# A change to a kernel

A Trainium2 kernel in Tile. Each change is traced through the code before it is run; then its result is given, and at the end why.

## The inputs

From the reference program:

~~~python
D_MODEL = 2048
BATCH = 1
SEQ = 256
DEPTH = 1
SB_HEADS = 8
SB_HEAD_DIM = 128
SB_WIDTH = SB_HEADS * SB_HEAD_DIM
SB_BLOCK = 128
SSD_D_INNER = 2048
SSD_HEAD_DIM = 64
SSD_HEADS = SSD_D_INNER // SSD_HEAD_DIM
SSD_GROUPS = 8
SSD_HEADS_PER_GROUP = SSD_HEADS // SSD_GROUPS
SSD_STATE = 128
SSD_CONV = 4
SSD_CHUNK = 256
SSD_CONV_CH = SSD_D_INNER + 2 * SSD_GROUPS * SSD_STATE
MEM_LEN = 256
MEM_HEADS = 4
MEM_HEAD_DIM = 256
MEM_WIDTH = MEM_HEADS * MEM_HEAD_DIM
N_BRANCHES = 3
NORM_EPS = 1e-6
IN_SPLITS = (SB_WIDTH, SB_WIDTH, SB_WIDTH, SB_WIDTH,
             SSD_D_INNER, SSD_CONV_CH, SSD_HEADS,
             MEM_WIDTH, MEM_WIDTH,
             N_BRANCHES * D_MODEL)
IN_WIDTH = sum(IN_SPLITS)
kernel_name = 'hybrid_stickbreak_ssd_memory_gated'
_drawn_inputs = setup_inputs
def setup_inputs(seed: int = 0) -> dict:
    key = jax.random.key(seed)
    ks = jax.random.split(key, 20)
    def dense(k, fan_in, fan_out):
        return jax.random.normal(k, (DEPTH, fan_in, fan_out), jnp.float32) * fan_in ** -0.5
    def gain(k, dim):
        return 1.0 + 0.02 * jax.random.normal(k, (DEPTH, dim), jnp.float32)
    dt0 = jnp.exp(jax.random.uniform(ks[8], (DEPTH, SSD_HEADS), jnp.float32,
                                     float(np.log(1e-3)), float(np.log(1e-1))))
    dt_bias = dt0 + jnp.log(-jnp.expm1(-dt0))
    a_log = jnp.log(jax.random.uniform(ks[9], (DEPTH, SSD_HEADS), jnp.float32, 1.0, 16.0))
    return {
        'x': jax.random.normal(ks[0], (BATCH, SEQ, D_MODEL), jnp.float32),
        'mem': jax.random.normal(ks[1], (BATCH, MEM_LEN, D_MODEL), jnp.float32),
        'norm_w': gain(ks[2], D_MODEL),
        'mem_norm_w': gain(ks[3], D_MODEL),
        'w_in': dense(ks[4], D_MODEL, IN_WIDTH),
        'b_gate': 0.01 * jax.random.normal(ks[5], (DEPTH, N_BRANCHES * D_MODEL), jnp.float32),
        'conv_w': jax.random.normal(ks[6], (DEPTH, SSD_CONV, SSD_CONV_CH), jnp.float32) * SSD_CONV ** -0.5,
        'conv_b': 0.01 * jax.random.normal(ks[7], (DEPTH, SSD_CONV_CH), jnp.float32),
        'dt_bias': dt_bias,
        'a_log': a_log,
        'd_skip': 1.0 + 0.1 * jax.random.normal(ks[10], (DEPTH, SSD_HEADS), jnp.float32),
        'ssd_norm_w': gain(ks[11], SSD_D_INNER),
        'w_mem_kv': dense(ks[12], D_MODEL, 2 * MEM_WIDTH),
        'w_branch_sb': dense(ks[13], SB_WIDTH, D_MODEL),
        'w_branch_ssd': dense(ks[14], SSD_D_INNER, D_MODEL),
        'w_branch_mem': dense(ks[15], MEM_WIDTH, D_MODEL),
        'w_out': dense(ks[16], D_MODEL, D_MODEL),
        'final_norm_w': 1.0 + 0.02 * jax.random.normal(ks[17], (D_MODEL,), jnp.float32),
    }
def setup_inputs(seed=0):
    import zlib
    import numpy as np
    out = dict(_drawn_inputs(seed))
    spreads = {}
    factors = {'norm_w': 3.555,
     'mem_norm_w': 8.0,
     'b_gate': 26.698,
     'conv_b': 58.076,
     'ssd_norm_w': 48.512,
     'final_norm_w': 8.01,
     'd_skip': 8.0}
    for name, (base, spread) in spreads.items():
        noise = np.random.default_rng([zlib.crc32(name.encode()), seed]).standard_normal(out[name].shape)
        drawn = base * np.exp(spread * noise) if base else spread * noise
        out[name] = __import__('jax').numpy.asarray(drawn.astype(out[name].dtype))
    for name, factor in factors.items():
        out[name] = (out[name] * factor).astype(out[name].dtype)
    return out
~~~

## The kernel

This version passes the check below. Parts that the changes do not touch are left out, as marked.

~~~python
import math
from collections import deque
from contextlib import ExitStack
import concourse.bass as bass
import concourse.tile as tile
from concourse import mybir
from concourse.masks import make_identity
from concourse._compat import with_exitstack
F32 = mybir.dt.float32
F32R = mybir.dt.float32r
AF = mybir.ActivationFunctionType
ALU = mybir.AluOpType
AX = mybir.AxisListType
P = 128
D = 2048
T = 256
NKT = D // P
GW = 512
KC = 2
EPS = 1e-6
RAWB = 4
NEG = -1.0e30
SB_HEADS = 8
MEM_HEADS = 4
SSD_GROUPS = 8
SSD_HEADS = 32
C_SBQ, C_SBK, C_SBV, C_SBZ = 0, 1024, 2048, 3072
C_SSDZ, C_XBC, C_DT = 4096, 6144, 10240
C_MEMQ, C_MEMZ, C_GATE = 10272, 11296, 12320
@with_exitstack
def trunk_kernel(
    ctx: ExitStack,
    tc: tile.TileContext,
    x, mem, norm_w, mem_norm_w, w_in, b_gate, conv_w, conv_b, dt_bias, a_log,
    d_skip, ssd_norm_w, w_mem_kv, w_branch_sb, w_branch_ssd, w_branch_mem,
    w_out, final_norm_w, out,
):
    nc = tc.nc
    const = ctx.enter_context(tc.tile_pool(name="const", bufs=1))
    big = ctx.enter_context(tc.tile_pool(name="big", bufs=16))
    stage = ctx.enter_context(tc.tile_pool(name="stage", bufs=3))
    tmp = ctx.enter_context(tc.tile_pool(name="tmp", bufs=2))
    sm = ctx.enter_context(tc.tile_pool(name="sm", bufs=4))
    dram = ctx.enter_context(tc.tile_pool(name="dram", bufs=1, space=bass.MemoryType.DRAM))
    psA = ctx.enter_context(tc.tile_pool(name="psA", bufs=4, space=bass.MemoryType.PSUM))
    psB = ctx.enter_context(tc.tile_pool(name="psB", bufs=4, space=bass.MemoryType.PSUM))
    cnt = [0]
    def nm(s):
        cnt[0] += 1
        return f"{s}_{cnt[0]}"
    def slot(shape, dt=F32, n="slot"):
        return big.tile(shape, dt, tag="slot", name=nm(n))
    def t4(shape, n="t4"):
        return tmp.tile(shape, F32, tag="t4", name=nm(n), bufs=3)
    def ta(shape, n):
        return tmp.tile(shape, F32, tag="ta", name=nm(n), bufs=3)
    def tb(shape, n):
        return tmp.tile(shape, F32, tag="tb", name=nm(n), bufs=4)
    def tq(shape, n):
        return tmp.tile(shape, F32, tag="tq", name=nm(n), bufs=2)
    def small(shape, n="small"):
        return sm.tile(shape, F32, tag="small", name=nm(n), bufs=12)
# ... lines 63 to 73 stand in the diff
    ones = const.tile([P, P], F32, name="ones")
# ... lines 75 to 87 stand in the diff
    lower = const.tile([P, P], F32, name="lower")
    nc.gpsimd.affine_select(out=lower, in_=ones, compare_op=ALU.is_ge, fill=0.0,
                            base=0, pattern=[[1, P]], channel_multiplier=-1)
    smask = const.tile([P, 3, P], F32, name="smask")
    nc.gpsimd.memset(smask, 0.0)
    for i in (0, 2):
        nc.gpsimd.affine_select(out=smask[:, i], in_=smask[:, 1], compare_op=ALU.is_gt,
                                fill=NEG, base=0, pattern=[[1, P]], channel_multiplier=-1)
    dmask = const.tile([P, P], F32, name="dmask")
    nc.gpsimd.affine_select(out=dmask, in_=smask[:, 1], compare_op=ALU.is_ge,
                            fill=NEG, base=0, pattern=[[1, P]], channel_multiplier=-1)
    hrow = const.tile([P, 3, SSD_HEADS], F32, name="hrow")
    for i, v in enumerate((dt_bias, a_log, d_skip)):
        nc.scalar.dma_start(hrow[:, i], v.partition_broadcast(P))
# ... lines 102 to 108 stand in the diff
        m = small([P, k], "ms")
        nc.gpsimd.tensor_scalar(m, ss, 1.0 / n, EPS, ALU.mult, ALU.add)
        nc.gpsimd.tensor_tensor(dst, m, mhalf[:, 0:k], ALU.pow)
    def split(hi, lo, src, scale=None):
        h32 = hi.bitcast(F32)
        if scale is None:
            nc.scalar.activation(hi, src, AF.Copy)
            nc.vector.tensor_tensor(lo, src, h32, ALU.subtract)
        else:
            nc.scalar.activation(hi, src, AF.Copy, scale=scale)
            nc.vector.scalar_tensor_tensor(lo, src, scale, h32, ALU.mult, ALU.subtract)
    class Cols:
        def __init__(self, nk, n):
            self.hi = [slot([P, 8, T], F32R, n + "h") for _ in range(nk // 8)]
# ... lines 123 to 184 stand in the diff
                nc.scalar.activation(dst[:, t, c0:c0 + GW], acc[t], AF.Copy,
                                     scale=scales[:, t:t + 1])
# ... lines 187 to 196 stand in the diff
        for j in range(2):
            for t in range(2):
                nc.tensor.transpose(ps[:, j, t * P:(t + 1) * P],
                                    rows[t][:, (k0 + j) * P:(k0 + j + 1) * P], ident)
# ... lines 201 to 215 stand in the diff
    xrows, xload = load_rows(x, "xrows")
    ss_m = const.tile([P, 2, 4], F32, name="ss_m")
    ss_x = const.tile([P, 2, 4], F32, name="ss_x")
# ... lines 219 to 260 stand in the diff
        for t in range(2):
            for d in range(2):
                nc.tensor.matmul(lg[:, t], qM[:, 2 * h + d, t * P:(t + 1) * P],
                                 kT[:, 2 * h + d], start=(d == 0), stop=(d == 1))
        yield
        mx = small([P, 2], "mx")
        nc.vector.tensor_reduce(mx, lg, AX.X, ALU.max)
        nmx = small([P, 2], "nmx")
# ... lines 269 to 279 stand in the diff
            for t in range(2):
                nc.tensor.transpose(pp[:, m, t * P:(t + 1) * P], pr[:, t, m * P:(m + 1) * P],
                                    ident)
        pT = tb([P, 2, T], "mpT")
# ... lines 284 to 329 stand in the diff
        nc.vector.tensor_tensor(z, r, r, ALU.mult)
        nc.vector.tensor_scalar(po, z, 2.0 / 19.0, 2.0 / 17.0, ALU.mult, ALU.add)
# ... lines 332 to 355 stand in the diff
        nc.tensor.matmul(lg[:, 0:256], kS[:, h, 0:P], qS[:, h], start=True, stop=True)
        nc.tensor.matmul(lg[:, 256:384], kS[:, h, P:T], qS[:, h, P:T], start=True, stop=True)
        yield
        lm = ta([P, 3 * P], "lm")
# ... lines 360 to 367 stand in the diff
        cu = bank([P, 3 * P], "scu")
        nc.tensor.matmul(cu[:, 0:128], upper, sp[:, 0:128], start=True, stop=True)
        nc.tensor.matmul(cu[:, 128:256], upper, sp[:, 128:256], start=True, stop=False)
        nc.tensor.matmul(cu[:, 128:256], ones, sp[:, 256:384], start=False, stop=True)
# ... lines 372 to 396 stand in the diff
            for t in range(2):
                nc.scalar.activation(zD[t][:, c0:c0 + GW], acc[t], AF.Copy,
                                     scale=rs_x[:, t:t + 1])
        return evac
# ... lines 401 to 443 stand in the diff
        xp = bank([P, 2, T], "xp")
        for b in range(2):
            i = 2 * g + b
            for t in range(2):
                nc.tensor.transpose(xp[:, t, b * P:(b + 1) * P],
                                    cT[i // 8][:, i % 8, t * P:(t + 1) * P], ident)
        acb = []
        for j in range(2):
            a = ta([P, 2, T], "acb")
            nc.sync.dma_start(a, acT[4 * g + 2 * j:4 * g + 2 * j + 2].partition_broadcast(P))
            acb.append(a)
        yield
        xn = tb([P, 2, T], "xn")
        nc.scalar.activation(xn, xp, AF.Copy)
        xs = tb([P, 2, T], "xs")
        xn4 = xn.rearrange("p t (h c) -> p t h c", c=64)
        for t in range(2):
            nc.gpsimd.tensor_tensor(xs.rearrange("p t (h c) -> p t h c", c=64)[:, t], xn4[:, t],
                                    dts[:, t, heads].unsqueeze(2).to_broadcast([P, 4, 64]),
                                    ALU.mult)
            nc.gpsimd.tensor_tensor(xn4[:, t], xn4[:, t],
                                    drow[:, heads].unsqueeze(2).to_broadcast([P, 4, 64]),
                                    ALU.mult)
        cb = bank([P, 3 * P], "cb")
        bT, cTT = cT[2], cT[3]
        nc.tensor.matmul(cb[:, 0:256], bT[:, g, 0:P], cTT[:, g], start=True, stop=True)
        nc.tensor.matmul(cb[:, 256:384], bT[:, g, P:T], cTT[:, g, P:T], start=True, stop=True)
        yield
        y = bank([P, 2, T], "y")
        for j in range(2):
            d = t4([P, 2, 3 * P], "dec")
            a = acb[j]
            am = tq([P, 2, T], "am")
            a4 = a.rearrange("p h (q t) -> p (h q) t", t=P)
            nc.gpsimd.tensor_tensor(am.rearrange("p h (q t) -> p (h q) t", t=P), a4,
                                    dmask.unsqueeze(1).to_broadcast([P, 4, P]), ALU.add)
            for e in range(2):
                hd = 4 * g + 2 * j + e
                n0, n1 = nac[:, 0, hd:hd + 1], nac[:, 1, hd:hd + 1]
                nc.scalar.activation(d[:, e, 0:P], am[:, e, 0:P], AF.Exp, bias=n0)
                nc.scalar.activation(d[:, e, P:T], a[:, e, P:T], AF.Exp, bias=n0)
                nc.scalar.activation(d[:, e, T:T + P], am[:, e, P:T], AF.Exp, bias=n1)
            nc.vector.tensor_tensor(d, d, cb.unsqueeze(1).to_broadcast([P, 2, 3 * P]), ALU.mult)
            yield
            for e in range(2):
                xc = slice((2 * j + e) * 64, (2 * j + e + 1) * 64)
                nc.tensor.matmul(y[:, 0, xc], d[:, e, 0:P], xs[:, 0, xc], start=True, stop=True)
                nc.tensor.matmul(y[:, 1, xc], d[:, e, P:T], xs[:, 0, xc], start=True, stop=False)
                nc.tensor.matmul(y[:, 1, xc], d[:, e, T:T + P], xs[:, 1, xc], start=False,
                                 stop=True)
            yield
        nc.vector.tensor_tensor(xn, y, xn, ALU.add)
        ss = small([P, 2], "gss")
        for t in range(2):
            nc.gpsimd.tensor_tensor(xn[:, t], xn[:, t], zD[t][:, cs], ALU.mult)
            nc.scalar.activation(xs[:, t], xn[:, t], AF.Square, accum_out=ss[:, t:t + 1])
        rs = small([P, 2], "grs")
        rsqrt_mean(rs, ss, T, 2)
# ... lines 502 to 521 stand in the diff
        def evac(acc):
            for t in range(2):
                nc.vector.scalar_tensor_tensor(sig[:, t], acc[t], rs_x[:, t:t + 1], gb,
                                               ALU.mult, ALU.add)
            nc.scalar.activation(sig, sig, AF.Sigmoid)
        return evac
    def branch_evac(br, g, sig):
        cs = slice(g * GW, (g + 1) * GW)
        def evac(acc):
            for t in range(2):
                if br == 0:
                    nc.vector.tensor_tensor(merged[t][:, cs], acc[t], sig[:, t], ALU.mult)
                else:
                    nc.vector.tensor_tensor(sig[:, t], acc[t], sig[:, t], ALU.mult)
# ... lines 536 to 551 stand in the diff
        if br == 2:
# ... lines 553 to 570 stand in the diff
    ssy = const.tile([P, 2, 4], F32, name="ssy")
    def out_half(t, g, acc, xr):
        cs = slice(g * GW, (g + 1) * GW)
        nc.vector.tensor_tensor(yo[t][:, cs], acc, xr, ALU.add)
        junk = tq([P, GW], "junk")
        nc.scalar.activation(junk, yo[t][:, cs], AF.Square, accum_out=ssy[:, t, g:g + 1])
        if g < 3:
            nc.gpsimd.tensor_tensor(yo[t][:, cs], yo[t][:, cs], fw[:, cs], ALU.mult)
    def x_chunk(g):
        xr = t4([P, 2, GW], "xr")
        nc.scalar.dma_start(
            xr, x[:, g * GW:(g + 1) * GW].rearrange("(t p) n -> p t n", p=P))
        return xr
    def out_evac(g):
        xr = x_chunk(g)
        def evac(acc):
            for t in range(2):
                out_half(t, g, acc[t], xr[:, t])
        return evac
    for g in range(3):
        gemm(mT[0], NKT, w_out, g * GW, out_evac(g))
    g = 3
    xr = x_chunk(g)
    his, los = [], []
    for k0 in range(0, NKT, KC):
        if k0 % 4 == 0:
            his.append(slot([P, 4, GW], F32R, "wlh"))
            los.append(slot([P, 4, GW], F32R, "wll"))
        raw = load_chunk(w_out, g * GW, GW, k0, KC)
        split(his[-1][:, k0 % 4:k0 % 4 + KC], los[-1][:, k0 % 4:k0 % 4 + KC], raw)
    for t in range(2):
        acc = psA.tile([P, GW], F32, tag="acc", name=nm("acc"))
        tt = slice(t * P, (t + 1) * P)
        for kt in range(NKT):
            lh, ll = mT[0].at(kt)
            wh, wl = his[kt // 4][:, kt % 4], los[kt // 4][:, kt % 4]
            nc.tensor.matmul(acc, lh[:, tt], wh, start=(kt == 0), stop=False)
            nc.tensor.matmul(acc, lh[:, tt], wl, start=False, stop=False)
            nc.tensor.matmul(acc, ll[:, tt], wh, start=False, stop=(kt == NKT - 1))
        out_half(t, g, acc, xr[:, t])
        s1 = small([P, 1], "fs")
        nc.vector.tensor_reduce(s1, ssy[:, t], AX.X, ALU.add)
        rs = small([P, 1], "frs")
        rsqrt_mean(rs, s1, D, 1)
        for q in (3, 0, 1, 2):
            cs = slice(q * GW, (q + 1) * GW)
            if q == 3:
                nc.vector.scalar_tensor_tensor(yo[t][:, cs], yo[t][:, cs], rs, fw[:, cs],
                                               ALU.mult, ALU.mult)
            elif q == 1:
                nc.vector.tensor_scalar(yo[t][:, cs], yo[t][:, cs], rs, None, ALU.mult)
            else:
                nc.scalar.activation(yo[t][:, cs], yo[t][:, cs], AF.Copy, scale=rs)
            eng = nc.sync if q % 2 else nc.scalar
            eng.dma_start(out[t * P:(t + 1) * P, cs], yo[t][:, cs])
_INS = ['x', 'mem', 'norm_w', 'mem_norm_w', 'w_in', 'b_gate', 'conv_w', 'conv_b', 'dt_bias',
        'a_log', 'd_skip', 'ssd_norm_w', 'w_mem_kv', 'w_branch_sb', 'w_branch_ssd',
        'w_branch_mem', 'w_out', 'final_norm_w']
_OUT = ((T, D), 'float32')
def kernel(**inputs):
    import numpy as _np
    import concourse.bacc as _bacc
    from concourse.bass_utils import run_bass_kernel_spmd as _run
    nc = _bacc.Bacc("TRN2", target_bir_lowering=False, num_devices=1)
    arrays, args = {}, []
    for name in _INS:
        a = _np.ascontiguousarray(inputs[name])
        if name != 'final_norm_w':
            a = a.reshape(a.shape[1:])
        arrays[f"in_{name}_dram"] = a
        args.append(nc.dram_tensor(f"in_{name}_dram", a.shape, mybir.dt.from_np(a.dtype),
# ... lines 642 to 646 left out
    return r.results[0]["out_0_dram"].reshape(1, T, D)
~~~

## The check

Each version is built for the chip and then run in the instruction-level simulator with its race detector on. The run must end, and the outputs must be finite and agree with the reference within bounds. A version can fail by a data race, a semaphore race, a deadlock, NaN or inf, wrong values, a read of memory that it has not written, or a refusal by the build. The simulator fills memory that was never written with NaN and refuses most reads of bytes that still belong to an earlier tile. Tile gives a tile its slot at its first write; tiles of one tag take their slots in the order in which the code first writes them, while other ready work may be reordered; a deadlock over slots is found when the kernel is built.

## Change 1, to the kernel above

~~~diff
--- before.py
+++ after.py
@@ -63,11 +63,12 @@
     def bank(shape, n="bank"):
         return psB.tile(shape, F32, tag="bank", name=nm(n))
     vrows_a = tb([P, P], "vrows_a")
-    vrows_b = tb([80, P], "vrows_b")
-    nc.scalar.dma_start(vrows_b[0:16], mem_norm_w.rearrange("(r c) -> r c", c=P))
-    nc.scalar.dma_start(vrows_b[16:32], norm_w.rearrange("(r c) -> r c", c=P))
-    nc.scalar.dma_start(vrows_b[32:48], ssd_norm_w.rearrange("(r c) -> r c", c=P))
-    nc.scalar.dma_start(vrows_b[48:80], conv_b.rearrange("(r c) -> r c", c=P))
+    vrows_b = tb([64, P], "vrows_b")
+    vrows_m = tb([16, P], "vrows_m")
+    nc.scalar.dma_start(vrows_m, mem_norm_w.rearrange("(r c) -> r c", c=P))
+    nc.scalar.dma_start(vrows_b[0:16], norm_w.rearrange("(r c) -> r c", c=P))
+    nc.scalar.dma_start(vrows_b[16:32], ssd_norm_w.rearrange("(r c) -> r c", c=P))
+    nc.scalar.dma_start(vrows_b[32:64], conv_b.rearrange("(r c) -> r c", c=P))
     nc.scalar.dma_start(vrows_a, conv_w.rearrange("j (r c) -> (j r) c", c=P))
     ident = const.tile([P, P], F32, name="ident")
     make_identity(nc, ident)
@@ -75,13 +76,13 @@
     nc.gpsimd.memset(ones, 1.0)
     mhalf = const.tile([P, 8], F32, name="mhalf")
     nc.gpsimd.memset(mhalf, -0.5)
-    vecs = const.tile([P, 80], F32, name="vecs")
+    memw = const.tile([P, 16], F32, name="memw")
+    vecs = const.tile([P, 64], F32, name="vecs")
     convw = const.tile([P, 4, 32], F32, name="convw")
-    vp = bank([P, 512], "vp")
-    nc.tensor.transpose(vp[:, 0:80], vrows_b, ident[0:80, 0:80])
-    nc.vector.tensor_copy(vecs, vp[:, 0:80])
-    memw, normw = vecs[:, 0:16], vecs[:, 16:32]
-    ssdw, convb = vecs[:, 32:48], vecs[:, 48:80]
+    normw, ssdw, convb = vecs[:, 0:16], vecs[:, 16:32], vecs[:, 32:64]
+    vp = bank([P, 16], "vp")
+    nc.tensor.transpose(vp, vrows_m, ident[0:16, 0:16])
+    nc.vector.tensor_copy(memw, vp)
     upper = const.tile([P, P], F32, name="upper")
     nc.gpsimd.affine_select(out=upper, in_=ones, compare_op=ALU.is_gt, fill=0.0,
                             base=0, pattern=[[-1, P]], channel_multiplier=1)
@@ -102,7 +103,9 @@
     dtb, arow, drow = hrow[:, 0], hrow[:, 1], hrow[:, 2]
     rs_mem = const.tile([P, 2], F32, name="rs_mem")
     rs_x = const.tile([P, 2], F32, name="rs_x")
-    rs_q = const.tile([P, 2], F32, name="rs_q")
+    rbc_m = const.tile([P, T], F32, name="rbc_m")
+    rbc_x = const.tile([P, T], F32, name="rbc_x")
+    rbc_q = const.tile([P, T], F32, name="rbc_q")
     dts = const.tile([P, 2, SSD_HEADS], F32, name="dts")
     nac = const.tile([P, 2, SSD_HEADS], F32, name="nac")
     def rsqrt_mean(dst, ss, n, k):
@@ -123,62 +126,77 @@
             self.lo = [slot([P, 8, T], F32R, n + "l") for _ in range(nk // 8)]
         def at(self, kt):
             return self.hi[kt // 8][:, kt % 8], self.lo[kt // 8][:, kt % 8]
-    background = deque()
-    def pump(n=1):
-        for _ in range(n):
-            if not background:
+    lanes = [deque(), deque()]
+    post = deque()
+    turn = [0]
+    def advance(lane):
+        while lane:
+            try:
+                next(lane[0])
                 return
-            g = background.popleft()
-            try:
-                next(g)
-                background.insert(min(1, len(background)), g)
             except StopIteration:
-                pass
+                lane.popleft()
+    def pump():
+        turn[0] += 1
+        if post:
+            post.popleft()()
+        advance(lanes[turn[0] % 2])
     def drain():
-        while background:
+        while lanes[0] or lanes[1] or post:
             pump()
     def load_chunk(w, c0, width, k0, kc):
         raw = stage.tile([P, kc, width], F32, tag="raw", name=nm("raw"), bufs=RAWB)
         nc.sync.dma_start(
             raw, w[k0 * P:(k0 + kc) * P, c0:c0 + width].rearrange("(k p) n -> p k n", p=P))
         return raw
-    def gemm(lhs, nk, w, c0, evac, width=GW, kc=KC, before=None, pumps=1):
+    def gemm(lhs, nk, w, c0, evac, cols=False, before=None, pumps=True):
         acc = [psA.tile([P, GW], F32, tag="acc", name=nm("acc")) for _ in range(2)]
-        for k0 in range(0, nk, kc):
+        for k0 in range(0, nk, KC):
             if before is not None:
                 before(k0)
-            raw = load_chunk(w, c0, width, k0, kc)
-            wh = stage.tile([P, kc, width], F32R, tag="wh", name=nm("wh"))
-            wl = stage.tile([P, kc, width], F32R, tag="wl", name=nm("wl"))
+            raw = load_chunk(w, c0, GW, k0, KC)
+            wh = stage.tile([P, KC, GW], F32R, tag="wh", name=nm("wh"))
+            wl = stage.tile([P, KC, GW], F32R, tag="wl", name=nm("wl"))
             split(wh, wl, raw)
-            for j in range(kc):
+            for j in range(KC):
                 kt = k0 + j
                 lh, ll = lhs.at(kt)
+                first, last = kt == 0, kt == nk - 1
+                if cols:
+                    for b in range(4):
+                        a = acc[b // 2][:, (b % 2) * T:(b % 2 + 1) * T]
+                        bs = slice(b * P, (b + 1) * P)
+                        nc.tensor.matmul(a, wh[:, j, bs], lh, start=first and b % 2 == 0,
+                                         stop=False, skip_group_check=True)
+                        nc.tensor.matmul(a, wh[:, j, bs], ll, start=False, stop=False,
+                                         skip_group_check=True)
+                        nc.tensor.matmul(a, wl[:, j, bs], lh, start=False, stop=last,
+                                         skip_group_check=True)
+                    continue
                 for t in range(2):
-                    a = acc[t][:, 0:width]
+                    a = acc[t]
                     tt = slice(t * P, (t + 1) * P)
-                    nc.tensor.matmul(a, lh[:, tt], wh[:, j], start=(kt == 0), stop=False)
+                    nc.tensor.matmul(a, lh[:, tt], wh[:, j], start=first, stop=False)
                     nc.tensor.matmul(a, lh[:, tt], wl[:, j], start=False, stop=False)
-                    nc.tensor.matmul(a, ll[:, tt], wh[:, j], start=False, stop=(kt == nk - 1))
-            pump(pumps)
+                    nc.tensor.matmul(a, ll[:, tt], wh[:, j], start=False, stop=last)
+            if pumps:
+                pump()
+        if cols:
+            acc = [a.rearrange("p (b t) -> p b t", t=T) for a in acc]
         evac(acc)
-    def natural(acc, scales):
-        n = t4([P, 2, GW], "nat")
-        for t in range(2):
-            nc.scalar.activation(n[:, t], acc[t], AF.Copy, scale=scales[:, t:t + 1])
-        return n
-    def to_cols(dst, b0, scales):
+    def to_cols(dst, b0, scale):
         def evac(acc):
-            n = natural(acc, scales)
             for pr in range(2):
-                ps = bank([P, 2, T], "tc")
-                for b in range(2):
-                    for t in range(2):
-                        blk = (2 * pr + b) * P
-                        nc.tensor.transpose(ps[:, b, t * P:(t + 1) * P],
-                                            n[:, t, blk:blk + P], ident)
-                nc.vector.tensor_copy(dst[:, b0 + 2 * pr:b0 + 2 * pr + 2], ps)
+                nc.vector.tensor_tensor(dst[:, b0 + 2 * pr:b0 + 2 * pr + 2], acc[pr],
+                                        scale.unsqueeze(1).to_broadcast([P, 2, T]), ALU.mult)
         return evac
+    def spread(dst, rs):
+        dg = tq([P, 2, P], "dg")
+        ps = bank([P, T], "rbc")
+        for t in range(2):
+            nc.vector.tensor_scalar(dg[:, t], ident, rs[:, t:t + 1], None, ALU.mult)
+            nc.tensor.matmul(ps[:, t * P:(t + 1) * P], ones, dg[:, t], start=True, stop=True)
+        nc.vector.tensor_copy(dst, ps)
     def to_rows(dst, c0, scales):
         def evac(acc):
             for t in range(2):
@@ -187,10 +205,9 @@
         return evac
     def load_rows(src, n):
         rows = [slot([P, D], F32, n) for _ in range(2)]
-        def part(q):
-            for t in range(2):
-                nc.sync.dma_start(rows[t][:, q * 512:(q + 1) * 512],
-                                  src[t * P:(t + 1) * P, q * 512:(q + 1) * 512])
+        def part(c0, c1):
+            for t in range(2):
+                nc.sync.dma_start(rows[t][:, c0:c1], src[t * P:(t + 1) * P, c0:c1])
         return rows, part
     def rows_to_cols(rows, dst, w, k0):
         ps = bank([P, 2, T], "xt")
@@ -201,15 +218,15 @@
         for j in range(2):
             hi, lo = dst.at(k0 + j)
             split(hi, lo, ps[:, j], scale=w[:, k0 + j:k0 + j + 1])
-    def row_scales(rows, dst, q, ss):
+    def row_squares(rows, ss, q):
         for t in range(2):
             junk = tq([P, 512], "junk")
             nc.scalar.activation(junk, rows[t][:, q * 512:(q + 1) * 512], AF.Square,
                                  accum_out=ss[:, t, q:q + 1])
-        if q == 3:
-            s1 = small([P, 2], "s1")
-            nc.vector.tensor_reduce(s1, ss, AX.X, ALU.add)
-            rsqrt_mean(dst, s1, D, 2)
+    def row_scales(dst, ss):
+        s1 = small([P, 2], "s1")
+        nc.vector.tensor_reduce(s1, ss, AX.X, ALU.add)
+        rsqrt_mean(dst, s1, D, 2)
     memT = Cols(NKT, "memT")
     hT = Cols(NKT, "hT")
     mrows, mload = load_rows(mem, "mrows")
@@ -219,42 +236,52 @@
     kT = slot([P, 8, T], F32, "kT")
     vM = slot([P, 2, 1024], F32, "vM")
     def before0(k0):
-        if k0 % 4 == 0:
-            mload(k0 // 4)
+        if k0 < 4:
+            mload(k0 * P, (k0 + 2) * P)
+        elif k0 % 4 == 0:
+            mload(k0 * P, (k0 + 4) * P)
         rows_to_cols(mrows, memT, memw, k0)
-        if k0 % 4 == 2:
-            row_scales(mrows, rs_mem, k0 // 4, ss_m)
+        if k0 >= 8:
+            row_squares(mrows, ss_m, (k0 - 8) // 2)
     def x_steps():
-        nc.tensor.transpose(vp[:, 80:208], vrows_a, ident)
-        nc.vector.tensor_copy(convw.rearrange("p a b -> p (a b)"), vp[:, 80:208])
-        for q in range(4):
-            xload(q)
+        ps = bank([P, P], "cwp")
+        nc.tensor.transpose(ps, vrows_a, ident)
+        nc.vector.tensor_copy(convw.rearrange("p a b -> p (a b)"), ps)
+        ps = bank([P, 64], "vecp")
+        nc.tensor.transpose(ps, vrows_b, ident[0:64, 0:64])
+        nc.vector.tensor_copy(vecs, ps)
+        spread(rbc_m, rs_mem)
         yield
         for k0 in range(0, NKT, 2):
             rows_to_cols(xrows, hT, normw, k0)
-            if k0 % 4 == 2:
-                row_scales(xrows, rs_x, k0 // 4, ss_x)
+            if k0 >= 8:
+                row_squares(xrows, ss_x, (k0 - 8) // 2)
             yield
-        nc.vector.tensor_scalar(rs_q, rs_x, SB_SCALE, None, ALU.mult)
-    SB_SCALE = 128.0 ** -0.5
-    gemm(memT, NKT, w_mem_kv, 0, to_cols(kT, 0, rs_mem), before=before0, pumps=0)
-    background.append(x_steps())
-    gemm(memT, NKT, w_mem_kv, 512, to_cols(kT, 4, rs_mem))
+        row_scales(rs_x, ss_x)
+        spread(rbc_x, rs_x)
+        nc.vector.tensor_scalar(rbc_q, rbc_x, 128.0 ** -0.5, None, ALU.mult)
+    gemm(memT, NKT, w_mem_kv, 1024, to_rows(vM, 0, rs_mem), before=before0, pumps=False)
+    row_scales(rs_mem, ss_m)
+    for q in range(4):
+        xload(q * 512, (q + 1) * 512)
+    lanes[0].append(x_steps())
+    gemm(memT, NKT, w_mem_kv, 1024 + GW, to_rows(vM, GW, rs_mem))
     for g in range(2):
-        gemm(memT, NKT, w_mem_kv, 1024 + g * GW, to_rows(vM, g * GW, rs_mem))
+        gemm(memT, NKT, w_mem_kv, g * GW, to_cols(kT, 4 * g, rbc_m), cols=True)
     drain()
+    wdt = tb([P, NKT, SSD_HEADS], "wdt")
+    nc.sync.dma_start(wdt, w_in[:, C_DT:C_DT + SSD_HEADS].rearrange("(k p) n -> p k n", p=P))
     qM = slot([P, 8, T], F32, "qM")
-    zM = slot([P, 2, 1024], F32, "zM")
-    for g in range(2):
-        gemm(hT, NKT, w_in, C_MEMQ + g * GW, to_cols(qM, 4 * g, rs_x))
-    for g in range(2):
-        gemm(hT, NKT, w_in, C_MEMZ + g * GW, to_rows(zM, g * GW, rs_x))
-    zS = slot([P, 2, 1024], F32, "zS")
-    for g in range(2):
-        gemm(hT, NKT, w_in, C_SBZ + g * GW, to_rows(zS, g * GW, rs_x))
+    zM = slot([P, 8, T], F32, "zM")
+    zS = slot([P, 8, T], F32, "zS")
+    for dst, c0 in ((qM, C_MEMQ), (zM, C_MEMZ), (zS, C_SBZ)):
+        for g in range(2):
+            gemm(hT, NKT, w_in, c0 + g * GW, to_cols(dst, 4 * g, rbc_x), cols=True)
     for z in (zM, zS):
-        for t in range(2):
-            nc.scalar.activation(z[:, t], z[:, t], AF.Silu)
+        for q in range(2):
+            ins = nc.scalar.activation(z[:, 4 * q:4 * q + 4], z[:, 4 * q:4 * q + 4], AF.Silu)
+    with tc.issue_after(ins.ins):
+        explog = nc.scalar.preload_act_table_set("natural_log_exp_and_others")
     oM = Cols(8, "oM")
     def mem_head(h):
         lg = bank([P, 2, T], "mlg")
@@ -269,11 +296,14 @@
         nc.vector.tensor_scalar(nmx, mx, -1.0 / 16.0, None, ALU.mult)
         pr = ta([P, 2, T], "mpr")
         sums = small([P, 2], "sums")
-        for t in range(2):
-            nc.scalar.activation(pr[:, t], lg[:, t], AF.Exp, bias=nmx[:, t:t + 1],
-                                 scale=1.0 / 16.0, accum_out=sums[:, t:t + 1])
+        with tc.issue_after(explog.ins):
+            for t in range(2):
+                nc.scalar.activation(pr[:, t], lg[:, t], AF.Exp, bias=nmx[:, t:t + 1],
+                                     scale=1.0 / 16.0, accum_out=sums[:, t:t + 1])
         rec = small([P, 2], "rec")
         nc.vector.reciprocal(rec, sums)
+        for t in range(2):
+            nc.vector.tensor_scalar(pr[:, t], pr[:, t], rec[:, t:t + 1], None, ALU.mult)
         yield
         pp = bank([P, 2, T], "mpp")
         for m in range(2):
@@ -284,46 +314,39 @@
         nc.vector.tensor_copy(pT, pp)
         yield
         po = bank([P, 2, T], "mpo")
-        for t in range(2):
+        for d in range(2):
             for m in range(2):
-                nc.tensor.matmul(po[:, t], pT[:, m, t * P:(t + 1) * P],
-                                 vM[:, m, h * T:(h + 1) * T], start=(m == 0), stop=(m == 1))
+                c = h * T + d * P
+                nc.tensor.matmul(po[:, d], vM[:, m, c:c + P], pT[:, m],
+                                 start=(m == 0), stop=(m == 1))
         yield
         o = tq([P, 2, T], "mo")
-        for t in range(2):
-            nc.vector.scalar_tensor_tensor(o[:, t], po[:, t], rec[:, t:t + 1],
-                                           zM[:, t, h * T:(h + 1) * T], ALU.mult, ALU.mult)
-        yield
-        ot = bank([P, 2, T], "mot")
-        for b in range(2):
-            for t in range(2):
-                nc.tensor.transpose(ot[:, b, t * P:(t + 1) * P], o[:, t, b * P:(b + 1) * P],
-                                    ident)
-        split(oM.hi[0][:, 2 * h:2 * h + 2], oM.lo[0][:, 2 * h:2 * h + 2], ot)
-        yield
-    for h in range(MEM_HEADS):
-        background.append(mem_head(h))
-    qS = slot([P, 8, T], F32, "qS")
-    kS = slot([P, 8, T], F32, "kS")
-    vS = slot([P, 2, 1024], F32, "vS")
-    for g in range(2):
-        gemm(hT, NKT, w_in, C_SBQ + g * GW, to_cols(qS, 4 * g, rs_q))
-    for g in range(2):
-        gemm(hT, NKT, w_in, C_SBK + g * GW, to_cols(kS, 4 * g, rs_x))
-    for g in range(2):
-        gemm(hT, NKT, w_in, C_SBV + g * GW, to_rows(vS, g * GW, rs_x))
-    drain()
+        nc.vector.tensor_tensor(o, po, zM[:, 2 * h:2 * h + 2], ALU.mult)
+        split(oM.hi[0][:, 2 * h:2 * h + 2], oM.lo[0][:, 2 * h:2 * h + 2], o)
+        yield
     acT = dram.tile([SSD_HEADS, T], F32, name="acT")
-    def dt_evac(acc):
+    def dt_steps():
+        acc = bank([P, 2, SSD_HEADS], "dtp")
+        for k0 in range(0, NKT, 2):
+            for kt in (k0, k0 + 1):
+                for t in range(2):
+                    for i, part in enumerate(hT.at(kt)):
+                        nc.tensor.matmul(acc[:, t], part[:, t * P:(t + 1) * P].bitcast(F32),
+                                         wdt[:, kt], start=(kt + t + i == 0),
+                                         stop=(kt == NKT - 1 and i == 1),
+                                         skip_group_check=True)
+            yield
         w = t4([P, 7, 2, SSD_HEADS], "dtw")
         xv, ab, den, r, z, po, adt = (w[:, i] for i in range(7))
         for t in range(2):
-            nc.vector.scalar_tensor_tensor(xv[:, t], acc[t][:, 0:32], rs_x[:, t:t + 1], dtb,
+            nc.vector.scalar_tensor_tensor(xv[:, t], acc[:, t], rs_x[:, t:t + 1], dtb,
                                            ALU.mult, ALU.add)
+        av = small([P, SSD_HEADS], "av")
         nc.scalar.activation(ab, xv, AF.Abs)
-        nc.scalar.activation(ab, ab, AF.Exp, scale=-1.0)
-        av = small([P, SSD_HEADS], "av")
-        nc.scalar.activation(av, arow, AF.Exp)
+        with tc.issue_after(explog.ins):
+            nc.scalar.activation(ab, ab, AF.Exp, scale=-1.0)
+            nc.scalar.activation(av, arow, AF.Exp)
+        yield
         nc.vector.tensor_scalar(den, ab, 2.0, None, ALU.add)
         nc.vector.reciprocal(r, den)
         nc.vector.tensor_tensor(r, r, ab, ALU.mult)
@@ -332,24 +355,42 @@
         for k in range(15, 0, -2):
             nc.vector.tensor_tensor(po, po, z, ALU.mult)
             nc.vector.tensor_scalar(po, po, 2.0 / k, None, ALU.add)
+            if k % 4 == 3:
+                yield
         nc.vector.tensor_tensor(po, po, r, ALU.mult)
         nc.vector.scalar_tensor_tensor(dts.rearrange("p a b -> p (a b)"),
                                        xv.rearrange("p a b -> p (a b)"), 0.0,
                                        po.rearrange("p a b -> p (a b)"), ALU.max, ALU.add)
         nc.vector.tensor_tensor(adt, dts, av.unsqueeze(1).to_broadcast([P, 2, SSD_HEADS]),
                                 ALU.mult)
+        yield
         ps = bank([P, 512], "acps")
         nc.tensor.matmul(ps[:, 0:32], lower, adt[:, 0], start=True, stop=True)
         nc.tensor.matmul(ps[:, 32:64], ones, adt[:, 0], start=True, stop=False)
         nc.tensor.matmul(ps[:, 32:64], lower, adt[:, 1], start=False, stop=True)
         nc.vector.tensor_copy(nac.rearrange("p a b -> p (a b)"), ps[:, 0:64])
+        yield
         pt = bank([SSD_HEADS, T], "act")
         for t in range(2):
             nc.tensor.transpose(pt[:, t * P:(t + 1) * P], nac[:, t], ident)
         at = tq([SSD_HEADS, T], "at")
         nc.vector.tensor_scalar(at, pt, -1.0, None, ALU.mult)
         nc.scalar.dma_start(acT, at)
+        yield
+    lanes[0].append(dt_steps())
+    for h in range(MEM_HEADS):
+        lanes[1 - h % 2].append(mem_head(h))
+    qS = slot([P, 8, T], F32, "qS")
+    kS = slot([P, 8, T], F32, "kS")
+    vS = slot([P, 2, 1024], F32, "vS")
+    for g in range(2):
+        gemm(hT, NKT, w_in, C_SBQ + g * GW, to_cols(qS, 4 * g, rbc_q), cols=True)
+    for g in range(2):
+        gemm(hT, NKT, w_in, C_SBK + g * GW, to_cols(kS, 4 * g, rbc_x), cols=True)
+    for g in range(2):
+        gemm(hT, NKT, w_in, C_SBV + g * GW, to_rows(vS, g * GW, rs_x))
     oS = Cols(8, "oS")
+    sb_last = []
     def sb_head(h):
         hs = slice(h * P, (h + 1) * P)
         lg = bank([P, 3 * P], "slg")
@@ -360,8 +401,9 @@
         nc.vector.tensor_tensor(lm, lg, smask.rearrange("p a b -> p (a b)"), ALU.add)
         sp = tb([P, 3 * P], "sp")
         nc.scalar.activation(sp, lm, AF.Abs)
-        nc.scalar.activation(sp, sp, AF.Exp, scale=-1.0)
-        nc.scalar.activation(sp, sp, AF.Ln, bias=ones[:, 0:1])
+        with tc.issue_after(explog.ins):
+            nc.scalar.activation(sp, sp, AF.Exp, scale=-1.0)
+            nc.scalar.activation(sp, sp, AF.Ln, bias=ones[:, 0:1])
         nc.vector.scalar_tensor_tensor(sp, lm, 0.0, sp, ALU.max, ALU.add)
         nc.gpsimd.tensor_tensor(lm, lm, sp, ALU.subtract)
         yield
@@ -372,25 +414,21 @@
         nc.tensor.matmul(cu[:, 256:384], upper, sp[:, 256:384], start=True, stop=True)
         yield
         nc.vector.tensor_tensor(lm, lm, cu, ALU.subtract)
-        nc.scalar.activation(lm, lm, AF.Exp)
-        yield
-        po = bank([P, 2, P], "spo")
-        nc.tensor.matmul(po[:, 0], lm[:, 0:128], vS[:, 0, hs], start=True, stop=True)
-        nc.tensor.matmul(po[:, 1], lm[:, 128:256], vS[:, 0, hs], start=True, stop=False)
-        nc.tensor.matmul(po[:, 1], lm[:, 256:384], vS[:, 1, hs], start=False, stop=True)
-        yield
-        o = tq([P, 2, P], "so")
-        nc.vector.tensor_tensor(o, po, zS[:, :, hs], ALU.mult)
-        yield
-        ot = bank([P, T], "sot")
-        for t in range(2):
-            nc.tensor.transpose(ot[:, t * P:(t + 1) * P], o[:, t], ident)
-        split(oS.hi[0][:, h], oS.lo[0][:, h], ot)
-        yield
-    nc.scalar.preload_act_table_set("natural_log_exp_and_others")
-    gemm(hT, NKT, w_in, C_DT, dt_evac, width=SSD_HEADS, kc=NKT)
+        with tc.issue_after(explog.ins):
+            sb_last.append(nc.scalar.activation(lm, lm, AF.Exp))
+        yield
+        po = bank([P, T], "spo")
+        nc.tensor.matmul(po, vS[:, 0, hs], lm[:, 0:256], start=True, stop=False,
+                         skip_group_check=True)
+        nc.tensor.matmul(po[:, P:T], vS[:, 1, hs], lm[:, 256:384], start=False, stop=True,
+                         skip_group_check=True)
+        yield
+        o = tq([P, T], "so")
+        nc.vector.tensor_tensor(o, po, zS[:, h], ALU.mult)
+        split(oS.hi[0][:, h], oS.lo[0][:, h], o)
+        yield
     for h in range(SB_HEADS):
-        background.append(sb_head(h))
+        lanes[h % 2].append(sb_head(h))
     zD = [slot([P, D], F32, "zD") for _ in range(2)]
     def z_evac(c0):
         def evac(acc):
@@ -401,43 +439,40 @@
     for g in range(4):
         gemm(hT, NKT, w_in, C_SSDZ + g * GW, z_evac(g * GW))
     cT = [slot([P, 8, T], F32, "cT") for _ in range(4)]
-    def conv_steps(n, g, pr):
-        ps = bank([P, 2, T], "cv")
-        for b in range(2):
-            for t in range(2):
-                blk = (2 * pr + b) * P
-                nc.tensor.transpose(ps[:, b, t * P:(t + 1) * P], n[:, t, blk:blk + P], ident)
-        for b in range(2):
-            i = 4 * g + 2 * pr + b
-            u = ps[:, b]
-            a = cT[i // 8][:, i % 8]
-            nc.scalar.activation(a, u, AF.Identity, bias=convb[:, i:i + 1],
-                                 scale=convw[:, 3, i:i + 1])
-            for s in range(1, 4):
-                nc.vector.scalar_tensor_tensor(a[:, s:T], u[:, 0:T - s],
-                                               convw[:, 3 - s, i:i + 1], a[:, s:T],
-                                               ALU.mult, ALU.add)
     def conv_evac(g):
         def evac(acc):
-            n = natural(acc, rs_x)
             for pr in range(2):
-                conv_steps(n, g, pr)
+                u2 = tq([P, 2, T], "cu")
+                nc.vector.tensor_tensor(u2, acc[pr], rbc_x.unsqueeze(1).to_broadcast([P, 2, T]),
+                                        ALU.mult)
+                post.append(lambda pr=pr, u2=u2: taps(u2, g, pr))
+        def taps(u2, g, pr):
+            for b in range(2):
+                i = 4 * g + 2 * pr + b
+                u = u2[:, b]
+                a = cT[i // 8][:, i % 8]
+                nc.scalar.activation(a, u, AF.Identity, bias=convb[:, i:i + 1],
+                                     scale=convw[:, 3, i:i + 1])
+                for s in range(1, 4):
+                    nc.vector.scalar_tensor_tensor(a[:, s:T], u[:, 0:T - s],
+                                                   convw[:, 3 - s, i:i + 1], a[:, s:T],
+                                                   ALU.mult, ALU.add)
         return evac
+    def silu(a):
+        while len(sb_last) < SB_HEADS:
+            yield
+        with tc.issue_after(sb_last[-1].ins):
+            nc.scalar.activation(a, a, AF.Silu)
+        yield
+    for i, g in enumerate((4, 5, 6, 7, 0, 1, 2, 3)):
+        gemm(hT, NKT, w_in, C_XBC + g * GW, conv_evac(g), cols=True)
+        if i < 4:
+            lanes[i % 2].append(silu(zD[i // 2][:, (i % 2) * 1024:(i % 2 + 1) * 1024]))
+    while post:
+        pump()
     for g in (4, 5, 6, 7, 0, 1, 2, 3):
-        gemm(hT, NKT, w_in, C_XBC + g * GW, conv_evac(g))
-    drain()
+        lanes[g % 2].append(silu(cT[g // 2][:, 4 * (g % 2):4 * (g % 2) + 4]))
     oD = []
-    def silu_steps():
-        for z in zD:
-            for q in range(2):
-                nc.scalar.activation(z[:, q * 1024:(q + 1) * 1024],
-                                     z[:, q * 1024:(q + 1) * 1024], AF.Silu)
-                yield
-        for c in (2, 3, 0, 1):
-            for q in range(2):
-                nc.scalar.activation(cT[c][:, 4 * q:4 * q + 4], cT[c][:, 4 * q:4 * q + 4],
-                                     AF.Silu)
-                yield
     def ssd_group(g):
         heads = slice(4 * g, 4 * g + 4)
         cs = slice(g * T, (g + 1) * T)
@@ -502,20 +537,32 @@
         for t in range(2):
             nc.scalar.activation(zD[t][:, cs], xn[:, t], AF.Copy, scale=rs[:, t:t + 1])
         yield
-    def ssd_cols():
-        for g in range(SSD_GROUPS):
-            ot = bank([P, 2, T], "dot")
-            for b in range(2):
-                c = (2 * g + b) * P
-                for t in range(2):
-                    nc.tensor.transpose(ot[:, b, t * P:(t + 1) * P], zD[t][:, c:c + P], ident)
-            for b in range(2):
-                hi, lo = oD[0].at(2 * g + b)
-                split(hi, lo, ot[:, b], scale=ssdw[:, 2 * g + b:2 * g + b + 1])
-            yield
-    background.append(silu_steps())
+    def ssd_cols(g):
+        if not oD:
+            oD.append(Cols(NKT, "oD"))
+        ot = bank([P, 2, T], "dot")
+        for b in range(2):
+            c = (2 * g + b) * P
+            for t in range(2):
+                nc.tensor.transpose(ot[:, b, t * P:(t + 1) * P], zD[t][:, c:c + P], ident)
+        for b in range(2):
+            hi, lo = oD[0].at(2 * g + b)
+            split(hi, lo, ot[:, b], scale=ssdw[:, 2 * g + b:2 * g + b + 1])
+        yield
+    for i in range(SSD_GROUPS):
+        lanes[i % 2].append(ssd_group(i))
+    for i in range(SSD_GROUPS):
+        lanes[i % 2].append(ssd_cols(i))
     merged = [slot([P, D], F32, "merged") for _ in range(2)]
     mT = []
+    def merged_cols(k0):
+        ps = bank([P, 2, T], "mt")
+        for j in range(2):
+            for t in range(2):
+                nc.tensor.transpose(ps[:, j, t * P:(t + 1) * P],
+                                    merged[t][:, (k0 + j) * P:(k0 + j + 1) * P], ident)
+        split(mT[0].hi[k0 // 8][:, k0 % 8:k0 % 8 + 2], mT[0].lo[k0 // 8][:, k0 % 8:k0 % 8 + 2],
+              ps)
     def gate_evac(c0, sig):
         gb = tmp.tile([P, GW], F32, tag="gb", name=nm("gb"), bufs=1)
         nc.scalar.dma_start(gb, b_gate[c0:c0 + GW].partition_broadcast(P))
@@ -536,16 +583,9 @@
                     nc.gpsimd.tensor_tensor(merged[t][:, cs], merged[t][:, cs], sig[:, t],
                                             ALU.add)
             if br == 2:
+                post.append(lambda: None)
                 for pr in range(2):
-                    ps = bank([P, 2, T], "mt")
-                    k0 = 4 * g + 2 * pr
-                    for j in range(2):
-                        for t in range(2):
-                            nc.tensor.transpose(ps[:, j, t * P:(t + 1) * P],
-                                                merged[t][:, (k0 + j) * P:(k0 + j + 1) * P],
-                                                ident)
-                    split(mT[0].hi[k0 // 8][:, k0 % 8:k0 % 8 + 2],
-                          mT[0].lo[k0 // 8][:, k0 % 8:k0 % 8 + 2], ps)
+                    post.append(lambda pr=pr: merged_cols(4 * g + 2 * pr))
         return evac
     branches = ((4096, oM, 8, w_branch_mem), (0, oS, 8, w_branch_sb), (2048, None, 16, w_branch_ssd))
     for br, (g0, src, nk, wb) in enumerate(branches):
@@ -553,18 +593,10 @@
             drain()
             mT.append(Cols(NKT, "mT"))
             src = oD[0]
-        if br == 1:
-            drain()
-            oD.append(Cols(NKT, "oD"))
-            background.append(ssd_cols())
         for g in range(4):
             sig = t4([P, 2, GW], "sig")
             gemm(hT, NKT, w_in, C_GATE + g0 + g * GW, gate_evac(g0 + g * GW, sig))
             gemm(src, nk, wb, g * GW, branch_evac(br, g, sig))
-            if br == 0 and g == 0:
-                drain()
-                for i in range(SSD_GROUPS):
-                    background.append(ssd_group(i))
     yo = [slot([P, D], F32, "yo") for _ in range(2)]
     fw = slot([P, D], F32, "fw")
     nc.scalar.dma_start(fw, final_norm_w.partition_broadcast(P))
~~~

### Trace

1. Hunks in order.
 - `vrows_b` shrinks to [64, P] and `vrows_m` [16, P] is new (tag tb, 4 bufs). `vecs` becomes [P, 64] and `memw` its own tile.
 - `rs_q` goes; `rbc_m`, `rbc_x`, `rbc_q` [P, T] are added in const.
 - `background` becomes two `lanes` plus `post`. `gemm` loses `width`/`kc` and gains `cols`. `to_cols` now multiplies by a broadcast scale, and `spread` is new.
 - The `part` that `load_rows` returns takes column bounds. `row_scales` splits into `row_squares` and `row_scales`.
 - The mem phase is reordered: vM first, then kT. zM and zS become column tiles.
 - `mem_head`, `sb_head`, dt, conv, silu, `ssd_cols` and the mT transposes are restructured, with `issue_after` around the Exp and Ln calls.

2. Constants. `vrows_m` receives 16 rows, and `nc.tensor.transpose(vp, vrows_m, ident[0:16, 0:16])` writes 16 columns, which are copied to `memw`. `vrows_b` rows 0:16, 16:32 and 32:64 are norm, ssd and conv_b, matching `normw, ssdw, convb`. Three tb tiles fit 4 slots. `vecs` is filled in the first step of `x_steps`, before `rows_to_cols(xrows, hT, normw, k0)`. This closes.

3. Column GEMM. Each `acc` is one 2 KiB bank, and two blocks of 256 columns share it. `start=first and b % 2 == 0` puts the clear on b=0 and b=2 at kt=0 only. At kt=0, b=1 the bits are clear, so its first matmul overwrites, and later ones add. The Trainium skill's PSUM page names this idiom: the clear goes on the first matmul in the bank, with disjoint columns. The stationary operand is `wh[:, j, bs]` at 128 columns and the moving operand is `lh` at 256. At kt=15, `wl`·`lh` ends each group. The dt accumulator uses the same pattern: `start=(kt + t + i == 0)` is true once, and t=1 lands on clear bits. This closes.

4. `spread`: `ones` times diag(rs) gives rs[t] on every partition, [P, 256]. The second `start=True` clears bits, not the finished first half. The vector copy then writes `dst`. This closes, provided `rs` is written before the call.

5. Mem rows load. k0=0 loads columns 0:256, k0=2 loads 256:512, k0=4 loads 512:1024, then 8 and 12 follow. `rows_to_cols` at k0 reads columns k0·128 to k0·128+256, always loaded. `row_squares` runs at k0=8, 10, 12, 14 with q=0..3; q=3 reads 1536:2048, loaded at k0=12. So `ss_m` is full at k0=14.

6. Who writes `rs_mem`, and is that before its first read? In the old `row_scales`, `if q == 3:` ran `rsqrt_mean(dst, s1, D, 2)` inside `before0` at k0=14, before the end of the first GEMM. In the new code `before0` calls `row_squares` and not `row_scales`, and `row_squares` writes `ss[:, t, q:q + 1]` and never `rs_mem`. The only writer left is `row_scales(rs_mem, ss_m)`, which stands after this call:
 `gemm(memT, NKT, w_mem_kv, 1024, to_rows(vM, 0, rs_mem), before=before0, pumps=False)`.
 Inside it the loop runs k0=0..14 and then calls `evac(acc)` at once. The evac from `to_rows` issues `nc.scalar.activation(dst[:, t, c0:c0 + GW], acc[t], AF.Copy, scale=scales[:, t:t + 1])` with `scales = rs_mem`, for t=0 and t=1.

7. Could something defer that evac, or fill `rs_mem` sooner? `post` is used only by conv and by br == 2, and `to_rows` does not append to it. `pumps=False` and the lanes are empty at that point, so no background step runs. `rs_mem` is only declared by `const.tile([P, 2], F32, name="rs_mem")`, with no memset among the printed lines. Dependencies follow traced order, so the read comes first and the later `row_scales` write is ordered after it as a write-after-read, not before it. Both activations therefore take a per-partition scale from bytes that no instruction has written. This holds on every schedule. If the simulator let the read through, the NaN fill would enter `vM[:, :, 0:512]`.

8. The remaining uses of `rs_mem`. The second vM GEMM evacuates after `row_scales`, so it is fine. `spread(rbc_m, rs_mem)` runs in the first lane-0 advance of that GEMM, before the kT evac. `x_steps` needs 10 lane-0 advances; three pumped GEMMs give 12, and `drain()` follows. Its tail calls `row_scales(rs_x, ss_x)` before `spread(rbc_x, rs_x)`. These close.

9. Attention layouts. `po[:, d]` takes `vM[:, m, c:c + P]` against `pT[:, m]`, giving channels by time. `zM[:, 2 * h:2 * h + 2]` matches, and `rec` is applied to `pr` before its transposes. In `sb_head`, `po` covers 256 columns with a start, then columns 128:256 add the second key block. `zS[:, h]` is the head's 128 channels. These close.

10. Big slots (16). Before the first z GEMM, whose evac makes the first zD write, lane 0 has had 24 advances in six GEMMs: 16 for dt, 5 for head 1 and 3 for head 3. The last two steps of head 3 come in the first z GEMM, before its evac, so kT, vM, qM and zM are released in time. The first write to cT[0] falls after `sb_head` 6 ends in conv trip i=2, which frees zS, qS, kS and vS. `oD` is first written in br=1, after 32 advances per lane, when oM is released. No slot cycle appears.

11. `ta` has 3 slots and two ssd groups take 4 `acb` tiles. The fourth DMA waits for the first tile's readers, which run on other engines and do not need the fourth tile. No cycle appears.

12. The mT tail. After br=2, g=3, `post` holds an empty entry and `merged_cols` 12 and 14. The first w_out GEMM pumps them after k0=0, 2 and 4, before kt=12 is read. This closes.

13. Weighing. One fault is certain and comes at the first evacuation of the kernel: `rs_mem` is read as a scale before `row_scales` writes it. Nothing ranked ahead of it was found. The forecast is a failure as a read of never-written memory; NaN on the way is the nearest alternative label.

Verdict before the run: it reads memory that it has not written, or goes out of bounds (chance of passing: 3 in 100).

### Result

The version was refused by the build.

~~~text
ValueError: Not enough space for pool "tmp" with 32 kb per partition, max_allocated=0 in MemoryType.SB. There was 30.96875 kb per partition left
  Pool allocated at kernel.py:42
  line 677, in kernel: trunk_kernel(tc, *args, o)
~~~

## Trying a fix

The message says that pool `tmp` needs 32 kb per partition and 30.96875 kb were left. Recounted, `t4` takes 3 x 4 kb, `ta` 3 x 2, `tb` 4 x 2, `tq` 2 x 2 and `gb` 2: 32 kb. The change left that sum alone; its `rbc_m`, `rbc_x` and `rbc_q` add 3 kb to `const`, less the small `rs_q`. Pool `sm`, opened after `tmp`, likely still needs 12 x 128 bytes, so about 2.53 kb must be found. `rbc_m` lives only through the kT gemms and fits `tb`; `gb` fits `tq`, where one step's `am` is the only other live tile. Together they free 3 kb without cutting a rotation. Behind this waits the `rs_mem` fault of step 6: `row_scales` must run in `before0` at the last trip.

~~~diff
--- before.py
+++ after.py
@@ -104,5 +104,5 @@
     rs_mem = const.tile([P, 2], F32, name="rs_mem")
     rs_x = const.tile([P, 2], F32, name="rs_x")
-    rbc_m = const.tile([P, T], F32, name="rbc_m")
+    rbc_m = tb([P, T], "rbc_m")
     rbc_x = const.tile([P, T], F32, name="rbc_x")
     rbc_q = const.tile([P, T], F32, name="rbc_q")
@@ -244,4 +244,6 @@
         if k0 >= 8:
             row_squares(mrows, ss_m, (k0 - 8) // 2)
+        if k0 == NKT - KC:
+            row_scales(rs_mem, ss_m)
     def x_steps():
         ps = bank([P, P], "cwp")
@@ -262,5 +264,4 @@
         nc.vector.tensor_scalar(rbc_q, rbc_x, 128.0 ** -0.5, None, ALU.mult)
     gemm(memT, NKT, w_mem_kv, 1024, to_rows(vM, 0, rs_mem), before=before0, pumps=False)
-    row_scales(rs_mem, ss_m)
     for q in range(4):
         xload(q * 512, (q + 1) * 512)
@@ -565,5 +566,5 @@
               ps)
     def gate_evac(c0, sig):
-        gb = tmp.tile([P, GW], F32, tag="gb", name=nm("gb"), bufs=1)
+        gb = tq([P, GW], "gb")
         nc.scalar.dma_start(gb, b_gate[c0:c0 + GW].partition_broadcast(P))
         def evac(acc):
~~~

`tmp` falls to 30 kb while 31.96875 kb should be left, and the likely 1.5 kb of `sm` then leaves about 0.47 kb. `rbc_m` is the fourth `tb` tile, beside three row tiles whose reads come before its write. `gb` shares two `tq` slots with tiles that begin and end within one step, so no cycle should arise. `rs_mem` is now written before the first evacuation. The remaining risk is a fault in the large reordering that the refusal hid. Chance of passing: 77 in 100.

The patched version passed the check.

The run confirms that the pools now fit and that the four edits together pass; no hunk was tested alone, the 1.5 kb for `sm` stayed "likely", and the patched version was not run on a chip. The patch cures both faults and gives up `gb`'s own slot. `tq` also holds `cu` tiles, which outlive a step, but `while post: pump()` empties them before `gb`.

## Why change 1 failed

The rule is the one that the message states: a pool needs its whole size free in each partition, whatever is live at a time. The Trainium skill's SBUF page gives about 208 KiB usable. Before the change the smaller "const" left room for "tmp" as it stood.

The second rule is the check's: memory must be written before it is read. Before the change, `if q == 3:` wrote `rs_mem` inside the first GEMM, ahead of its evacuation.

On a chip. The build refuses this version, so no program exists and nothing reaches a chip.

The trace in hindsight. No step added up the space. Step 1 listed "`rbc_m`, `rbc_x`, `rbc_q` [P, T] are added in const" and no later step took that up; step 13 then said "Nothing ranked ahead of it was found" and forecast a read of never-written memory, where the build refused the version for want of space.

The printed code allows the sum: big 16 × 8192 = 131072 B, stage 4 × 4096 + 6 × 4096 = 40960 B, and const, with tiles padded to 32 B, about 9088 B. Against 208 KiB (212992 B), about 31872 B remain. The message's 31712 B is 160 B less, a part not identified here, but both are below 32768 B.

The fault in steps 6 and 7 stands in the printed order, but the build stopped before it could show. No run met it alone; the patched version removes it together with the shortage.

To carry over. When a change adds a tile to a pool, enlarges a tag's largest tile or raises its buffers, add every SBUF tag's buffers times its largest tile, padded, over all pools open together, and compare with the SBUF page's usable size before ranking any run-time fault.
